# A change to a kernel

A Trainium2 kernel in Tile. Each change is traced through the code before it is run; then its result is given, and at the end why.

## The inputs

From the reference program:

~~~python
D_MODEL = 1024
BATCH = 1
SEQ = 256
DEPTH = 2
GRID_W = 64
CTX_LEN = 256
EPS = 1e-6
ROPE_BASE = 10000.0
Q_BLOCK = 128
MLA_HEADS = 8
MLA_Q_RANK = 256
MLA_KV_RANK = 256
MLA_NOPE = 64
MLA_ROPE = 32
MLA_V = 64
MLA_SCALE = (MLA_NOPE + MLA_ROPE) ** -0.5
DIFF_HEADS = 4
DIFF_DH = 64
SWA_HEADS = 8
SWA_KV_HEADS = 2
SWA_DH = 64
WINDOW = 128
SWA_BLOCK = WINDOW
D_FF = -(-8 * D_MODEL // (3 * 256)) * 256
N_BRANCH = 3
BRANCH_A = MLA_HEADS * MLA_V
BRANCH_B = DIFF_HEADS * 2 * DIFF_DH
BRANCH_C = SWA_HEADS * SWA_DH
KV_SPLITS = (MLA_KV_RANK, MLA_ROPE, 2 * DIFF_HEADS * DIFF_DH, DIFF_HEADS * 2 * DIFF_DH,
             SWA_KV_HEADS * SWA_DH, SWA_KV_HEADS * SWA_DH)
Q_SPLITS = (MLA_Q_RANK, 2 * DIFF_HEADS * DIFF_DH, SWA_HEADS * SWA_DH, N_BRANCH * D_MODEL)
KV_WIDTH = sum(KV_SPLITS)
IN_WIDTH = KV_WIDTH + sum(Q_SPLITS)
kernel_name = 'hybrid_mla_diff_swa_prefix_dit'
_drawn_inputs = setup_inputs
def setup_inputs(seed: int = 0) -> dict:
    key = jax.random.key(seed)
    ks = iter(jax.random.split(key, 32))
    L, D = DEPTH, D_MODEL
    def nrm(shape, std=1.0):
        return jax.random.normal(next(ks), shape, jnp.float32) * std
    def w(shape, fan_in, gain=1.0):
        return nrm(shape, gain * fan_in ** -0.5)
    def gain_vec(shape):
        return 1.0 + nrm(shape, 0.05)
    return {
        'x': nrm((BATCH, SEQ, D)),
        'c': nrm((BATCH, D)),
        'ctx': nrm((BATCH, CTX_LEN, D)),
        'c_ctx': nrm((D,)),
        'w_ada': w((L, D, 6 * D), D, 0.5),
        'b_ada': nrm((L, 6 * D), 0.05),
        'attn_pre_norm': gain_vec((L, D)),
        'attn_post_norm': gain_vec((L, D)),
        'ffn_pre_norm': gain_vec((L, D)),
        'ffn_post_norm': gain_vec((L, D)),
        'w_in': w((L, D, IN_WIDTH), D),
        'mla_q_norm': gain_vec((L, MLA_Q_RANK)),
        'w_uq': w((L, MLA_Q_RANK, MLA_HEADS * (MLA_NOPE + MLA_ROPE)), MLA_Q_RANK),
        'mla_kv_norm': gain_vec((L, MLA_KV_RANK)),
        'w_ukv': w((L, MLA_KV_RANK, MLA_HEADS * (MLA_NOPE + MLA_V)), MLA_KV_RANK),
        'diff_lambda': nrm((L, 4, DIFF_DH), 0.1),
        'diff_norm': gain_vec((L, 2 * DIFF_DH)),
        'swa_sink': nrm((L, SWA_HEADS), 0.5),
        'w_branch_a': w((L, BRANCH_A, D), BRANCH_A),
        'w_branch_b': w((L, BRANCH_B, D), BRANCH_B),
        'w_branch_c': w((L, BRANCH_C, D), BRANCH_C),
        'w_o': w((L, D, D), D),
        'w_gate_up': w((L, D, 2 * D_FF), D),
        'w_down': w((L, D_FF, D), D_FF),
    }
def setup_inputs(seed=0):
    import zlib
    import numpy as np
    out = dict(_drawn_inputs(seed))
    spreads = {}
    factors = {'ffn_post_norm': 2.788,
     'mla_q_norm': 8.0,
     'mla_kv_norm': 7.331,
     'diff_lambda': 6.965,
     'swa_sink': 200.0,
     'diff_norm': 8.0,
     'w_branch_c': 3.836}
    for name, (base, spread) in spreads.items():
        noise = np.random.default_rng([zlib.crc32(name.encode()), seed]).standard_normal(out[name].shape)
        drawn = base * np.exp(spread * noise) if base else spread * noise
        out[name] = jnp.asarray(drawn.astype(out[name].dtype))
    for name, factor in factors.items():
        out[name] = (out[name] * factor).astype(out[name].dtype)
    return out
~~~

## The kernel

This version passes the check below. Parts that the changes do not touch are left out, as marked.

~~~python
import math
from contextlib import ExitStack
import numpy as np
import concourse.bass as bass
import concourse.tile as tile
from concourse import mybir
from concourse._compat import with_exitstack
F32 = mybir.dt.float32
F32R = mybir.dt.float32r
BF16 = mybir.dt.bfloat16
AF = mybir.ActivationFunctionType
ALU = mybir.AluOpType
AX = mybir.AxisListType
PSUM = bass.MemoryType.PSUM
DRAM = bass.MemoryType.DRAM
P = 128
D = 1024
KD = D // P
NTOK = 256
DEPTH = 2
EPS = 1e-6
GRID_W = 64
ROPE_BASE = 10000.0
MLA_SCALE = 96.0 ** -0.5
DFF = 2816
NF = DFF // P
MASKED = -1.0e30
O_CKV, O_KR, O_DK, O_DV, O_SK, O_SV = 0, 256, 288, 800, 1312, 1440
O_CQ, O_DQ, O_SQ, O_G = 1568, 1824, 2336, 2848
CA = 128 + 2
CB = 256 * 5
def _angles(axis_dim):
    r = np.repeat(np.arange(NTOK // GRID_W, dtype=np.float32), GRID_W)
    col = np.tile(np.arange(GRID_W, dtype=np.float32), NTOK // GRID_W)
    e = -np.arange(0, axis_dim, 2, dtype=np.float32) / np.float32(axis_dim)
    inv = np.power(np.float64(ROPE_BASE), e.astype(np.float64)).astype(np.float32)
    return r[None, :] * inv[:, None], col[None, :] * inv[:, None]
def _rope_tables(d):
    ang = _angles(d // 2)
    n = d // 4
    c, s = [], []
    for a in ang:
        cs, sn = np.cos(a.astype(np.float64)), np.sin(a.astype(np.float64))
        c += [cs, cs]
        s += [-sn, sn]
    return np.concatenate(c).astype(np.float32), np.concatenate(s).astype(np.float32)
def _constants():
# ... lines 48 to 54 left out
    b[:, 0:256] = np.tile(c64, (2, 1))
    b[:, 256:512] = np.tile(s64, (2, 1))
# ... lines 57 to 64 left out
    def __init__(self, blocks, compute, tag=""):
        self.blocks, self.compute, self.tag = blocks, compute, tag
@with_exitstack
def trunk(ctx: ExitStack, tc: tile.TileContext, x, c, cx, c_ctx, w_ada, b_ada, attn_pre, attn_post,
# ... lines 69 to 71 left out
    cp = ctx.enter_context(tc.tile_pool(name="cp", bufs=1))
    wp = ctx.enter_context(tc.tile_pool(name="wp", bufs=2))
    bp = ctx.enter_context(tc.tile_pool(name="bp", bufs=1))
    sp = ctx.enter_context(tc.tile_pool(name="sp", bufs=2))
    pp = ctx.enter_context(tc.tile_pool(name="pp", bufs=1, space=PSUM))
    dp = ctx.enter_context(tc.tile_pool(name="dp", bufs=1, space=DRAM))
    ctx.enter_context(tc.manual_schedule())
    BANKS = {"g": 4, "S": 2, "T": 1, "V": 1}
    def bank(tag="g"):
        return pp.tile([P, 512], F32, tag=tag, bufs=BANKS[tag], name=f"ps{tag}")
    def s8(shape, dt, name):
        return bp.tile(shape, dt, tag="s8", bufs=11, name=name)
    def small(shape, name, bufs=3, dt=F32):
        return sp.tile(shape, dt, tag=name, bufs=bufs, name=name)
    def work():
        return sp.tile([P, 512], F32, tag="w2", bufs=7, name="work")
    ca = cp.tile([P, CA], F32, name="ca")
    nc.sync.dma_start(ca, const_a)
    ident, sel_f = ca[:, 0:128], ca[:, 128:130]
    vr = cp.tile([64, P], F32, name="vr")
    nc.vector.memset(vr, 0.0)
    VC, VAP, VFP, VQ, VKV, VDN = 0, 16, 32, 48, 52, 56
    nc.sync.dma_start(vr[VC:VC + 8], c.rearrange("o (t p) -> (o t) p", p=P))
    nc.sync.dma_start(vr[VC + 8:VC + 16], c_ctx.rearrange("(t p) -> t p", p=P))
    nc.gpsimd.dma_start(vr[VAP:VAP + 16], attn_pre.rearrange("l (t p) -> (l t) p", p=P))
    nc.gpsimd.dma_start(vr[VFP:VFP + 16], ffn_pre.rearrange("l (t p) -> (l t) p", p=P))
    nc.gpsimd.dma_start(vr[VQ:VQ + 4], q_norm.rearrange("l (t p) -> (l t) p", p=P))
    nc.gpsimd.dma_start(vr[VKV:VKV + 4], kv_norm.rearrange("l (t p) -> (l t) p", p=P))
    nc.gpsimd.dma_start(vr[VDN:VDN + 2], diff_norm)
    br = cp.tile([96, P], F32, name="br")
    nc.gpsimd.dma_start(br, b_ada.rearrange("l (t p) -> (l t) p", p=P))
    mhalf = cp.tile([P, 4], F32, name="mhalf")
    nc.gpsimd.memset(mhalf, -0.5)
    ones = cp.tile([P, P], F32, name="ones")
    nc.gpsimd.memset(ones, 1.0)
    def split_into(hi, lo, src, scale=None):
        if scale is None:
            nc.scalar.copy(hi, src)
            nc.vector.tensor_tensor(lo, src, hi.bitcast(F32), ALU.subtract)
        else:
            nc.scalar.activation(hi, src, AF.Copy, scale=scale)
            nc.vector.scalar_tensor_tensor(lo, src, scale, hi.bitcast(F32), ALU.mult, ALU.subtract)
    NHL, NRAW = 3, 3
    units, flat, state = [], [], {"load": 0, "split": 0, "next": 0}
    def W(src, k, n, scale=None, keep=False, pieces=None):
        return {"src": pieces or [src], "k": k, "n": n, "scale": scale, "keep": keep}
    def add(blocks, compute, tag=""):
        u = Unit(blocks, compute, tag)
        units.append(u)
        for b in blocks:
            b["unit"] = u
            flat.append(b)
    def do_load(b):
        r = wp.tile([P, 1024], F32, tag="raw", bufs=NRAW, name="raw")
        b["raw"] = r[:, :b["k"] * b["n"]].rearrange("p (k n) -> p k n", k=b["k"])
        off = 0
        for s in b["src"]:
            n = s.shape[-1]
            nc.sync.dma_start(b["raw"][:, :, off:off + n], s.rearrange("(k p) n -> p k n", p=P))
            off += n
    def do_split(b):
        k, n = b["k"], b["n"]
        if b["keep"]:
            hl = s8([P, 2, 1024], F32R, "kept")
        else:
            hl = wp.tile([P, 2, 1024], F32R, tag="hl", bufs=NHL, name="hl")
        b["parts"] = [hl[:, i, :k * n].rearrange("p (k n) -> p k n", k=k) for i in range(2)]
        split_into(b["parts"][0], b["parts"][1], b.pop("raw"), b["scale"])
# ... lines 140 to 158 left out
    def run_unit():
        u = units[state["next"]]
        state["next"] += 1
        idx = flat.index(u.blocks[0]) if u.blocks else None
        if u.blocks:
            ahead(idx + len(u.blocks), sum(not b["keep"] for b in u.blocks), 2)
        yield from u.compute(*[b["parts"] for b in u.blocks])
    fill = {"D": None, "n": 0.0, "acc": 0.0}
    def fillers(cost):
        if fill["D"] is None:
            return
        fill["acc"] += cost * fill["n"]
        while fill["acc"] > 0:
            v = next(fill["D"], None)
            if v is None:
                fill["D"] = None
                return
            fill["acc"] -= v
    def flush():
        if fill["D"] is not None:
            for _ in fill["D"]:
                pass
        fill.update(D=None, acc=0.0)
    def start_fill(gen, rate):
        flush()
        fill.update(D=gen, n=rate, acc=0.0)
    def drive(n, side=None, ratio=1.0):
        acc = 0.0
        for _ in range(n):
            for cost in run_unit():
                fillers(cost)
                acc += cost * ratio
                while side is not None and acc > 0:
                    v = next(side, None)
                    if v is None:
                        side = None
                    else:
                        acc -= v
        if side is not None:
            for _ in side:
                pass
    def mm3(ps, a, b, asl, bsl, ks, first=True, last=True):
        for i, k in enumerate(ks):
            st, en = first and i == 0, last and i == len(ks) - 1
            nc.tensor.matmul(ps, lhsT=asl(a[0], k), rhs=bsl(b[0], k), start=st, stop=False)
            nc.tensor.matmul(ps, lhsT=asl(a[0], k), rhs=bsl(b[1], k), start=False, stop=False)
            nc.tensor.matmul(ps, lhsT=asl(a[1], k), rhs=bsl(b[0], k), start=False, stop=en)
            n = 1
            for s in ps.shape[1:]:
                n *= s
            yield 3 * n / 2400
    def now(gen):
        for _ in gen:
            pass
    def full(w, k):
        return w[:, k, :]
    def tok(t):
        return lambda w, k: w[:, k, t * P:(t + 1) * P]
    def cols(a, b):
        return lambda w, k: w[:, k, a:b]
    def rsqrt(ss, n, eps_n):
        r = small([P, n], f"rs{n}")
        nc.vector.tensor_scalar(r, ss, eps_n, None, ALU.add)
        o = small([P, n], f"rq{n}")
        nc.gpsimd.tensor_tensor(o, r, mhalf[:, :n], ALU.pow)
        return o
    def sumsq(src, ss):
        j = work().bitcast(BF16)[:, :src.shape[-1]]
        nc.scalar.activation(j, src, AF.Square, accum_out=ss)
    vt = cp.tile([P, 64], F32, name="vt")
    siluc = cp.tile([P, 32, KD], F32, name="siluc")
    nc.gpsimd.memset(siluc, 0.0)
    ps_ = bank("V")
    nc.tensor.transpose(ps_[:, :64], vr, ident[:64, :64])
    nc.vector.tensor_copy(vt, ps_[:, :64])
    nc.scalar.activation(siluc[:, 0:2, :], vt[:, VC:VC + 16].rearrange("p (s t) -> p s t", s=2), AF.Silu)
    bt = cp.tile([P, 96], F32, name="bt")
    ps_ = bank("V")
    nc.tensor.transpose(ps_[:, :96], br, ident[:96, :96])
    nc.vector.tensor_copy(bt, ps_[:, :96])
    mods = {}
    def mod_finish(l, kind, q, m, pv):
        ns = pv.shape[-1]
        o = l * 48 + kind * 8 + 2 * q
        b = bt[:, o:o + 2].rearrange("p (f o) -> p f o", o=1).to_broadcast([P, 2, ns])
        mq = m[:, 2 * q:2 * q + 2, :ns]
        nc.vector.tensor_tensor(mq, pv, b, ALU.add)
        if kind in (1, 4):
            off = (VAP if kind == 1 else VFP) + 8 * l + 2 * q
            w = vt[:, off:off + 2].rearrange("p (f o) -> p f o", o=1).to_broadcast([P, 2, ns])
            nc.vector.scalar_tensor_tensor(mq, mq, 1.0, w, ALU.add, ALU.mult)
            nc.vector.tensor_scalar(mq, mq, 32.0, None, ALU.mult)
    def mod_tile(kind):
        return cp.tile([P, KD, 2], F32, tag=f"mod{kind}", name=f"mod{kind}")
    def ada_dve(l, kind, ns):
        gate = kind in (2, 5)
        m = bp.tile([P, 2, D], F32, tag="gw", bufs=1, name="gw") if gate else mod_tile(kind)
        mods[l, kind] = m
        src = w_ada[l]
        def raw(q, h):
            w = sp.tile([P, 4, 256], F32, tag="xt", bufs=2, name="aw")
            c0 = kind * D + q * 256
            nc.sync.dma_start(w, src[h * 512:(h + 1) * 512, c0:c0 + 256].rearrange("(k p) n -> p k n", p=P))
            return w
        nxt = raw(0, 0)
        for q in range(4):
            acc = sp.tile([P, 2, 256], F32, tag="acc", bufs=1, name="acc")
            if gate:
                bw = sp.tile([P, 2, 256], F32, tag="bw", bufs=1, name="bw")
                post = attn_post if kind == 2 else ffn_post
                c0 = kind * D + q * 256
                nc.gpsimd.dma_start(bw[:, 0], b_ada[l:l + 1, c0:c0 + 256].to_broadcast([P, 256]))
                nc.gpsimd.dma_start(bw[:, 1], post[l:l + 1, q * 256:(q + 1) * 256].to_broadcast([P, 256]))
            for h in range(2):
                w = nxt
                if (q, h) != (3, 1):
                    nxt = raw(q + h, 1 - h)
                for k in range(4):
                    for s in range(ns):
                        sc = siluc[:, s, 4 * h + k:4 * h + k + 1]
                        if h == 0 and k == 0:
                            nc.vector.tensor_scalar(acc[:, s], w[:, k], sc, None, ALU.mult)
                        else:
                            nc.vector.scalar_tensor_tensor(acc[:, s], w[:, k], sc, acc[:, s], ALU.mult, ALU.add)
                    yield 0.34 * ns
            ps = bank("T")
            if gate:
                for s in range(ns):
                    nc.tensor.matmul(ps[:, s * 256:(s + 1) * 256], lhsT=ones, rhs=acc[:, s], start=True, stop=True)
                pv = ps[:, :256 * ns].rearrange("p (s n) -> p s n", s=ns)
                mq = m[:, :ns, q * 256:(q + 1) * 256]
                nc.vector.tensor_tensor(mq, pv, bw[:, 0:1].to_broadcast([P, ns, 256]), ALU.add)
                for s in range(ns):
                    nc.vector.scalar_tensor_tensor(mq[:, s], mq[:, s], 32.0, bw[:, 1], ALU.mult, ALU.mult)
            else:
                for f in range(2):
                    for s in range(ns):
                        nc.tensor.matmul(ps[:, f * ns + s:f * ns + s + 1], lhsT=acc[:, s, f * P:(f + 1) * P],
                                         rhs=ones[:, 0:1], start=True, stop=True)
                mod_finish(l, kind, q, m, ps[:, :2 * ns].rearrange("p (f s) -> p f s", s=ns))
            yield 0.3
    def chain(*gens):
        for g in gens:
            yield from g
    cur = {}
    for t in range(4):
        src = cx if t < 2 else x
        cur[t] = src[0, (t % 2) * P:(t % 2 + 1) * P, :]
    def hT_tiles():
        return [bp.tile([P, KD, 512], F32R, tag="hT", bufs=2, name="hT") for _ in range(2)]
    def load_x(t):
        xt = sp.tile([P, D], F32, tag="xt", bufs=2, name="xt")
        nc.gpsimd.dma_start(xt, cur[t])
        return xt
    def normed(xt):
        ss = small([P, 1], "ssn")
        sumsq(xt, ss)
        r = rsqrt(ss, 1, D * EPS)
        xn = []
        for b in range(2):
            xn.append(work())
            nc.vector.tensor_scalar(xn[b], xt[:, b * 512:(b + 1) * 512], r, None, ALU.mult)
        return xn
    def transposed(xn, tag="T"):
        ps = bank(tag)
        for k in range(4):
            nc.tensor.transpose(ps[:, k * P:(k + 1) * P], xn[:, k * P:(k + 1) * P], ident)
        return ps.rearrange("p (k n) -> p k n", k=4)
    def modulate_T(xn, t, hT, col, ms, mb):
        s = 1 if t < 2 else 0
        for b in range(2):
            pv = transposed(xn[b])
            f = work().rearrange("p (k n) -> p k n", k=4)
            ks = slice(4 * b, 4 * b + 4)
            if b == 0:
                nc.vector.tensor_tensor(f, pv, ms[:, ks, s:s + 1].to_broadcast([P, 4, P]), ALU.mult)
                nc.gpsimd.tensor_tensor(f, f, mb[:, ks, s:s + 1].to_broadcast([P, 4, P]), ALU.add)
            else:
                for k in range(4):
                    nc.scalar.activation(f[:, k, :], pv[:, k, :], AF.Identity,
                                         scale=ms[:, 4 + k, s:s + 1], bias=mb[:, 4 + k, s:s + 1])
            split_into(hT[0][:, ks, col:col + P], hT[1][:, ks, col:col + P], f)
            yield 0.43
    def add_residual(t, ys, ss, gw, xt):
        s = 1 if t < 2 else 0
        for h in range(2):
            if (t, h) not in ss:
                ss[t, h] = small([P, 1], "ssy", bufs=8)
                sumsq(ys[h], ss[t, h])
        sm = small([P, 1], "smy")
        nc.vector.tensor_scalar(sm, ss[t, 0], ss[t, 1], D * EPS, ALU.add, ALU.add)
        r = small([P, 1], "ry")
        nc.gpsimd.tensor_tensor(r, sm, mhalf[:, :1], ALU.pow)
        for h, y in enumerate(ys):
            hs = slice(h * 512, (h + 1) * 512)
            yt = work()
            nc.vector.scalar_tensor_tensor(yt, y, r, gw[:, s, hs], ALU.mult, ALU.mult)
            (nc.gpsimd if h == 0 else nc.vector).tensor_tensor(xt[:, hs], xt[:, hs], yt, ALU.add)
    zT = [s8([P, 4, 512], F32, "zT") for _ in range(2)]
    xts = [load_x(0), load_x(1)]
    aws = {}
    def ada_load(kind, q):
        w = s8([P, 2, 4, 256], F32, "aw")
        for h in range(2):
            nc.sync.dma_start(w[:, h], w_ada[0, h * 512:(h + 1) * 512, kind * D + q * 256:kind * D + (q + 1) * 256]
                              .rearrange("(k p) n -> p k n", p=P))
        aws[kind, q] = w
    for q in range(4):
        for kind in (1, 0):
            ada_load(kind, q)
    cb = cp.tile([P, CB], F32, name="cb")
    nc.gpsimd.dma_start(cb, const_b)
    c64, s64 = cb[:, 0:256], cb[:, 256:512]
    c32, s32 = cb[:, 768:1024], cb[:, 1024:1280]
    identr = cp.tile([P, P], F32R, name="identr")
    nc.vector.tensor_copy(identr, ident)
    maskr = cp.tile([P, 2, P], F32R, name="maskr")
    nc.vector.tensor_copy(maskr, cb[:, 512:768].rearrange("p (a b) -> p a b", a=2))
    sink = cp.tile([P, DEPTH * 8], F32, name="sink")
    nc.gpsimd.dma_start(sink, swa_sink.rearrange("l h -> (l h)").rearrange("(o n) -> o n", o=1).to_broadcast([P, DEPTH * 8]))
    nsink = cp.tile([P, DEPTH * 8], F32, name="nsink")
    nc.vector.tensor_scalar(nsink, sink, -1.0, None, ALU.mult)
    for t in range(4):
        xn = normed(xts[t])
        if t < 2:
            xts.append(load_x(t + 2))
        for b in range(2):
            pv = transposed(xn[b], "g")
            dst = zT[b][:, :, t * P:(t + 1) * P]
            if b:
                nc.scalar.copy(dst, pv)
            else:
                nc.vector.tensor_copy(dst, pv)
    hT = hT_tiles()
    mods[0, 1], mods[0, 0] = mod_tile(1), mod_tile(0)
    for q in range(4):
        for kind in (1, 0):
            w = aws[kind, q]
            ps = bank("S")
            for k in range(KD):
                j = 32 * (k % 4)
                nc.tensor.matmul(ps[j:j + 32, :256], lhsT=siluc[:, :, k], rhs=w[:, k // 4, k % 4, :], start=k < 4, stop=k >= 4)
            asb = work()[:, :256]
            nc.vector.tensor_copy(asb, ps[:, :256])
            ps = bank("V")
            for f in range(2):
                nc.tensor.matmul(ps[:, 2 * f:2 * f + 2], lhsT=asb[:, f * P:(f + 1) * P], rhs=sel_f, start=True, stop=True)
            mod_finish(0, kind, q, mods[0, kind], ps[:, :4].rearrange("p (f s) -> p f s", s=2))
        for k in (2 * q, 2 * q + 1):
            f = work()
            for s in range(2):
                cs = slice(256 * (1 - s), 256 * (2 - s))
                nc.vector.tensor_scalar(f[:, cs], zT[k // 4][:, k % 4, cs], mods[0, 1][:, k, s:s + 1], mods[0, 0][:, k, s:s + 1],
                                        ALU.mult, ALU.add)
            split_into(hT[0][:, k], hT[1][:, k], f)
    SH16 = [i ^ 16 for i in range(32)]
    SH8 = [i ^ 8 for i in range(32)]
    def rope(dst, ps, rows, cos, sin, mask):
        n = ps.shape[-1]
        sh = sp.tile([P, 256], F32, tag="rsh", bufs=2, name="rsh")[rows, :n]
        t1 = sp.tile([P, 256], F32, tag="rt1", bufs=2, name="rt1")[rows, :n]
        nc.vector.stream_shuffle(sh, ps, mask)
        nc.vector.tensor_tensor(t1, ps, cos[rows], ALU.mult)
        nc.gpsimd.tensor_tensor(sh, sh, sin[rows], ALU.mult)
        nc.gpsimd.tensor_tensor(dst, t1, sh, ALU.add)
    def attend(steps):
        n = len(steps)
        for j in range(n + 4):
            if 0 <= j - 4 < n:
                steps[j - 4].get("F", lambda: None)()
            if j < n:
                steps[j]["S"]()
            if 0 <= j - 1 < n:
                steps[j - 1]["E"]()
            yield steps[j]["cost"][0] if j < n else 0.2
            if 0 <= j - 2 < n and "T" in steps[j - 2]:
                steps[j - 2]["T"]()
                yield steps[j - 2]["cost"][1]
            if 0 <= j - 3 < n and "V" in steps[j - 3]:
                steps[j - 3]["V"]()
                yield steps[j - 3]["cost"][2]
    def softmax_exp(st, ps, nk, sm, nm, floor=None):
        nc.vector.tensor_reduce(nm, ps[:, :nk], AX.X, ALU.max, negate=True)
        if floor is not None:
            nc.vector.tensor_scalar(nm, nm, floor, None, ALU.min)
        st["p"] = work()
        nc.scalar.activation(st["p"][:, :nk], ps[:, :nk], AF.Exp, bias=nm, accum_out=sm)
    def p_T(st, nk, act):
        pt = bank("T")
        for k in range(nk // P):
            nc.tensor.transpose(pt[:, k * P:(k + 1) * P], st["p"][:, k * P:(k + 1) * P], ident)
        st["pT"] = work()
        if act:
            nc.scalar.copy(st["pT"][:, :nk], pt[:, :nk])
        else:
            nc.vector.tensor_copy(st["pT"][:, :nk], pt[:, :nk])
    def weigh(st, nk, av, v):
        n = nk // P
        for k in range(n):
            nc.tensor.matmul(av, lhsT=st["pT"][:, k * P:(k + 1) * P], rhs=v(k), start=k == 0, stop=k == n - 1)
    def out_T(o, f, oT, qts, scale=None):
        pt = bank("T")
        for i, t in enumerate(qts):
            nc.tensor.transpose(pt[:, i * P:(i + 1) * P], o[:, t], ident)
        n = P * len(qts)
        split_into(oT[0][:, f, 512 - n:512], oT[1][:, f, 512 - n:512], pt[:, :n], scale)
    L = [{} for _ in range(DEPTH)]
    L[0]["hT"] = hT
    def head64_steps(l, env, bn, qk, v, floor, mask):
        qts, nq = env["qts"], len(env["qts"])
        steps = []
        for h in range(8):
            hs = {}
            for i, t in enumerate(qts):
                nk = 256 if t < 2 else 512
                st = {"cost": (nk * 4 / 2400, nk / P * 0.107, nk / P * 0.107)}
                def S(st=st, h=h, t=t, nk=nk, i=i, hs=hs):
                    if i == 0:
                        hs["sm"], hs["nm"] = small([P, 4], "sm"), small([P, 4], "nm")
                    st["ps"] = bank("S")
                    q, k = qk(h, t, nk)
                    m = mask(t)
                    nc.tensor.matmul(st["ps"][:, :nk], lhsT=q, rhs=k, start=True, stop=m is None)
                    if m is not None:
                        nc.tensor.matmul(st["ps"][:, m[0] * P:(m[0] + 1) * P], lhsT=identr, rhs=maskr[:, m[1], :], start=False, stop=True)
                def E(st=st, h=h, nk=nk, i=i, hs=hs):
                    softmax_exp(st, st["ps"], nk, hs["sm"][:, i:i + 1], hs["nm"][:, i:i + 1], floor and floor(h))
                def T(st=st, nk=nk, i=i):
                    p_T(st, nk, i % 2)
                def V(st=st, h=h, nk=nk, i=i, hs=hs):
                    if i == 0:
                        hs["av"] = bank("V")
                    weigh(st, nk, hs["av"][:, i * 64:(i + 1) * 64], lambda k: v(h, k))
                    if i < nq - 1:
                        return
                    if floor is not None:
                        es = small([P, 4], "es")
                        nc.scalar.activation(es[:, :nq], hs["nm"][:, :nq], AF.Exp, bias=sink[:, l * 8 + h:l * 8 + h + 1])
                        nc.vector.tensor_tensor(hs["sm"][:, :nq], hs["sm"][:, :nq], es[:, :nq], ALU.add)
                    rs = small([P, 4], "rsm")
                    nc.vector.reciprocal(rs[:, :nq], hs["sm"][:, :nq])
                    if h % 2 == 0:
                        env["o", bn] = work().rearrange("p (t e) -> p t e", e=P)
                    nc.vector.tensor_tensor(env["o", bn][:, qts[0]:4, (h % 2) * 64:(h % 2 + 1) * 64],
                                            hs["av"][:, :64 * nq].rearrange("p (t e) -> p t e", e=64),
                                            rs[:, :nq].rearrange("p (t o) -> p t o", o=1).to_broadcast([P, nq, 64]), ALU.mult)
                st.update(S=S, E=E, T=T, V=V)
                if h % 2 and i == nq - 1:
                    st["F"] = lambda h=h: out_T(env["o", bn], h // 2, env["oT", bn], qts)
                steps.append(st)
        return steps
    def diff_steps(l, env):
        qts, nq = env["qts"], len(env["qts"])
        steps = []
# ... lines 513 to 520 left out
                    def S(st=st, h=h, t=t, nk=nk, m=m):
                        rows = slice(64 * m, 64 * m + 64)
                        st["ps"] = bank("S")
                        nc.tensor.matmul(st["ps"][:, :nk], lhsT=env["dqT"][rows, h, t * P:(t + 1) * P], rhs=env["dkT"][rows, h, 0:nk],
                                         start=True, stop=True)
                    def E(st=st, nk=nk, m=m, pair=pair):
                        if m == 0:
                            pair["sm"] = small([P, 2], "sm2")
                        softmax_exp(st, st["ps"], nk, pair["sm"][:, m:m + 1], small([P, 1], "nmd", bufs=4))
                        if m == 0:
                            return
                        rs = small([P, 2], "rsd")
                        nc.vector.reciprocal(rs, pair["sm"])
                        nc.vector.tensor_tensor(rs[:, 1:2], rs[:, 1:2], env["lam"], ALU.mult)
                        p0, p1 = pair[0]["p"], pair[1]["p"]
                        nc.vector.tensor_scalar(p1[:, :nk], p1[:, :nk], rs[:, 1:2], None, ALU.mult)
                        nc.vector.scalar_tensor_tensor(p1[:, :nk], p0[:, :nk], rs[:, 0:1], p1[:, :nk], ALU.mult, ALU.subtract)
                    st.update(S=S, E=E)
                    if m == 1:
                        def T(st=st, nk=nk):
                            p_T(st, nk, 1)
# ... lines 542 to 561 left out
    def mixers(l):
# ... lines 563 to 565 left out
        NQ = 512 - TQ0
        qts = env["qts"] = [2, 3] if last else [0, 1, 2, 3]
        wl = w_in[l]
        def norm_T(ps, n, t, dst, wcol, extra=None):
            ss = small([P, 1], "ssn")
            sumsq(ps[:, :256], ss)
# ... lines 572 to 590 left out
        def kr_out(t, ps):
            dst = env["krT"][64:96, t * P:(t + 1) * P]
            if t < 2:
                nc.scalar.copy(dst, ps)
            else:
                cs = slice((t - 2) * P, (t - 1) * P)
                rope(dst, ps, slice(64, 96), c32[:, cs], s32[:, cs], SH8)
        def two_part(tag):
            t_ = s8([P, 2, 2, 512], F32R, tag)
            return [t_[:, 0], t_[:, 1]]
        CK = ((0, 3), (3, 6), (6, 8))
        def later(gens):
            for g in gens:
                next(g, None)
# ... lines 605 to 623 left out
            def ckv1(*parts):
                env["ckvT"], env["krT"] = two_part("ckvT"), s8([P, 512], F32, "krT")
                for t in range(4):
                    ps = bank()
                    for j, (k0, k1) in enumerate(CK):
                        yield from mm3(ps[:, :288], [a[:, k0:k1] for a in env["hT"]], parts[j], tok(t), full, range(k1 - k0), j == 0, j == 2)
                    env["nt", t] = norm_T(ps, 288, t, env["ckvT"], 2, kr_out)
                    next(env["nt", t])
                    if t:
                        next(env["nt", t - 1])
            add([W(wl[k0 * P:k1 * P, 0:288], k1 - k0, 288) for k0, k1 in CK], ckv1, "ckv")
        def cq(*parts):
            env["cqT"] = two_part("cqT")
            for i, t in enumerate(qts):
                ps = bank()
                for j in range(2):
                    yield from mm3(ps[:, :256], [a[:, 4 * j:4 * j + 4] for a in env["hT"]], parts[j], tok(t), full, range(4), j == 0, j == 1)
                env["nq", t] = norm_T(ps, 256, t, env["cqT"], 0)
                next(env["nq", t])
                next(env["nt", 3] if i == 0 else env["nq", qts[i - 1]])
        add([W(wl[512 * j:512 * j + 512, O_CQ:O_CQ + 256], 4, 256) for j in range(2)], cq, "cq")
        def proj_T(parts, dst, n0, do_scale=None):
            ps = bank()
            n = 512 - n0
            yield from mm3(ps[:, :n], parts, env["hT"], full, cols(n0, 512), range(KD))
            if n0 == 0:
                nc.scalar.copy(dst[:, 0:256], ps[:, 0:256])
            rope(dst[:, 256:512], ps[:, n - 256:n], slice(0, P), c64, s64, SH16)
        def dkq(name, i, n0):
            def f(parts):
                if i == 0:
                    env[name] = s8([P, 4, 512], F32, name)
                yield from proj_T(parts, env[name][:, i, :], n0)
                if name == "dkT" and i == 0:
                    next(env["nq", 3])
            return f
# ... lines 660 to 678 left out
        def uq(g):
            def f(parts):
                qT = env["qT", g] = s8([P, 4, 512], F32, "qT")
                for h in range(4):
                    ps = bank()
                    yield from mm3(ps[:96, :NQ], parts, env["cqT"], cols(h * 96, (h + 1) * 96), cols(TQ0, 512), range(2))
                    if not last:
                        nc.scalar.copy(qT[0:96, h, 0:256], ps[0:96, 0:256])
                    nc.scalar.copy(qT[0:64, h, 256:512], ps[0:64, NQ - 256:NQ])
                    rope(qT[64:96, h, 256:512], ps[64:96, NQ - 256:NQ], slice(64, 96), c32, s32, SH8)
            return f
# ... lines 690 to 694 left out
        def sk(parts):
            env["sx"] = s8([P, 2, 512], F32, "sx")
            yield from proj_T(parts, env["sx"][:, 0], 0)
        def sv(parts):
            ps = bank()
            yield from mm3(ps, parts, env["hT"], full, full, range(KD))
            vT = work()
            nc.scalar.copy(vT, ps)
            env["vT"] = vT
        def sv_T():
            pt = bank()
            for t in range(4):
                nc.tensor.transpose(pt[:, t * P:(t + 1) * P], env["vT"][:, t * P:(t + 1) * P], ident)
            nc.scalar.copy(env["sx"][:, 1], pt)
        add([W(wl[:, O_SK:O_SK + P], KD, P)], sk, "sk")
        add([W(wl[:, O_SV:O_SV + P], KD, P)], sv, "sv")
        def sq(i):
            def f(parts):
                if i == 0:
                    env["sqT"] = s8([P, 4, 512], F32, "sqT")
                yield from proj_T(parts, env["sqT"][:, i, :], TQ0)
                if i == 0:
                    sv_T()
            return f
# ... lines 719 to 722 left out
            def f(parts):
                if j == 0:
                    env["dv"] = s8([P, 4, 512], F32, "dv")
                    env["pv"] = [bank() for _ in range(4)]
                for t in range(4):
                    yield from mm3(env["pv"][t], [a[:, 2 * j:2 * j + 2] for a in env["hT"]], parts, tok(t), full, range(2), j == 0, j == 3)
                    if j == 3:
                        if t % 2:
                            nc.scalar.copy(env["dv"][:, t], env["pv"][t])
                        else:
                            nc.vector.tensor_copy(env["dv"][:, t], env["pv"][t])
# ... lines 734 to 736 left out
        def gate(i):
            def f(parts):
                ps = bank()
                yield from mm3(ps[:, :NQ], parts, env["hT"], full, cols(TQ0, 512), range(KD))
                env["gt", i % 2] = work()[:, :NQ]
                nc.scalar.activation(env["gt", i % 2], ps[:, :NQ], AF.Tanh, scale=0.5)
            return f
# ... lines 744 to 786 left out
        def post(t):
            xt = env["xt"][t]
            add_residual(t, env["y", t], {}, mods[l, 2], xt)
            xd = dp.tile([P, D], F32, name=f"xd{l}_{t}")
# ... lines 791 to 803 left out
        def gu(i, g):
            def f(parts):
                ps = env["gu", g] = bank()
                yield from mm3(ps[:, :NQ], parts, env["hF"], full, cols(0, NQ), range(KD))
                if g:
                    gu_out(i, env["gu", 0], env["gu", 1])
            return f
        def gu_first(*parts):
            h = NQ // 2
            pss = [bank() for _ in range(4)]
            for hf in range(2):
                for j in range(4):
                    yield from mm3(pss[j][:, hf * h:hf * h + h], parts[j], env["hF"], full, cols(hf * h, hf * h + h), range(KD))
                    if hf and j % 2:
                        gu_out(j // 2, pss[j - 1], pss[j])
        def gu_out(i, pg, pu):
            if i % 2 == 0:
                env["aT"] = s8([P, 2, 2, 512], F32R, "aT")
            aT = env["aT"]
            sg = work()[:, :NQ]
            nc.scalar.activation(sg, pg[:, :NQ], AF.Silu)
            nc.vector.tensor_tensor(sg, sg, pu[:, :NQ], ALU.mult)
            split_into(aT[:, i % 2, 0, :NQ], aT[:, i % 2, 1, :NQ], sg)
            env["a", i] = [aT[:, i % 2, j, :] for j in range(2)]
        for i in range(NF):
            for g in range(2):
                add([W(w_gu[l][:, DFF * g + P * i:DFF * g + P * (i + 1)], KD, P)], gu(i, g), "gu")
        KO = 14
        def down(hf, k):
            def f(parts):
                if k == 0:
                    for t, tag in zip(qts, "gggg" if hf == 0 else "TSSV"):
                        env["y", t, hf] = bank(tag)
                for i, t in enumerate(qts):
                    for j in range(2):
                        yield from mm3(env["y", t, hf], [a[:, i * P:(i + 1) * P] for a in env["a", k + j]],
                                       [w[:, j, :] for w in parts], lambda w, k_: w, lambda w, k_: w, [0], k + j == 0,
                                       hf == 0 and k + j == NF - 1)
                if hf == 0 and k == NF - 2:
                    env["ssy"] = {}
                    for t in qts:
                        env["ssy"][t, 0] = small([P, 1], "ssy", bufs=8)
                        sumsq(env["y", t, 0], env["ssy"][t, 0])
            return f
        def down_last(t):
            def f(*parts):
                i = qts.index(t)
                if i == 0:
                    env["dl"] = parts
                    env["xt"] = {q: load_x(q) for q in qts[:2]}
                for k in range(KO, NF):
                    yield from mm3(env["y", t, 1], [a[:, i * P:(i + 1) * P] for a in env["a", k]],
                                   [w[:, k % 2, :] for w in env["dl"][(k - KO) // 2]], lambda w, k_: w, lambda w, k_: w, [0],
                                   False, k == NF - 1)
                env["ch", t] = post2(t)
                next(env["ch", t])
            return f
        def post2(t):
            xt = env["xt"][t]
            add_residual(t, [env["y", t, 0], env["y", t, 1]], env["ssy"], mods[l, 5], xt)
            i = qts.index(t)
            if last:
                nc.sync.dma_start(out[0, (t - 2) * P:(t - 1) * P, :], xt)
                yield 0
                return
            if t >= 2:
                xd = dp.tile([P, D], F32, name=f"xe{l}_{t}")
                nc.gpsimd.dma_start(xd, xt)
                cur[t] = xd
            xn = normed(xt)
            if i + 2 < len(qts):
                env["xt"][qts[i + 2]] = load_x(qts[i + 2])
            if i == 0:
                L[l + 1]["hT"] = hT_tiles()
            yield 0
            yield from modulate_T(xn, t, L[l + 1]["hT"], t * P, mods[l + 1, 1], mods[l + 1, 0])
        for hf in range(2):
            for k in range(0, NF if hf == 0 else KO, 2):
                add([W(w_dn[l][k * P:(k + 2) * P, hf * 512:(hf + 1) * 512], 2, 512)], down(hf, k), "dn")
        blocks = [W(w_dn[l][k * P:(k + 2) * P, 512:1024], 2, 512, keep=True) for k in range(KO, NF, 2)]
        for t in qts:
            add(blocks if t == qts[0] else [], down_last(t), "dl")
    def prepare(l):
        env = L[l]
        lam_init = 0.8 - 0.6 * math.exp(-0.3 * l)
        dl = work()[:, :256].rearrange("p (a b) -> p a b", a=4)
        nc.gpsimd.dma_start(dl, diff_lambda[l:l + 1].to_broadcast([P, 4, 64]))
        dpr = work()[:, :128].rearrange("p (a b) -> p a b", a=2)
        nc.vector.tensor_tensor(dpr, dl[:, 0::2, :], dl[:, 1::2, :], ALU.mult)
        dsm = small([P, 2], "dsm", bufs=1)
        nc.vector.tensor_reduce(dsm, dpr, AX.X, ALU.add)
        dex = small([P, 2], "dex", bufs=1)
        nc.scalar.activation(dex, dsm, AF.Exp)
        lam = env["lam"] = small([P, 1], "lam", bufs=2)
        nc.vector.tensor_scalar(lam, dex[:, 0:1], dex[:, 1:2], lam_init, ALU.subtract, ALU.add)
        dnw = env["dnw"] = small([P, 1], "dnw", bufs=2)
        nc.vector.tensor_scalar(dnw, vt[:, VDN + l:VDN + l + 1], (1.0 - lam_init) * math.sqrt(128.0), None, ALU.mult)
        qnw = env["qnw"] = small([P, 4], "qnw", bufs=2)
        nc.vector.tensor_scalar(qnw[:, 0:2], vt[:, VQ + 2 * l:VQ + 2 * l + 2], 16.0 * MLA_SCALE, None, ALU.mult)
        nc.vector.tensor_scalar(qnw[:, 2:4], vt[:, VKV + 2 * l:VKV + 2 * l + 2], 16.0, None, ALU.mult)
    for l in range(DEPTH):
        prepare(l)
        mixers(l)
    def oT_tiles(env, bn):
        env["oT", bn] = [s8([P, 4, 512], F32R, "oT") for _ in range(2)]
    def count(tags):
        n = state["next"]
        while n < len(units) and units[n].tag in tags:
            n += 1
        return n - state["next"]
    for l in range(DEPTH):
        env = L[l]
        last = l == DEPTH - 1
        qts = env["qts"]
        if l == 0:
            drive(count(("ckv", "cq")))
            start_fill(chain(ada_dve(0, 4, 2), ada_dve(0, 3, 2), ada_dve(0, 2, 2)), 0.25)
        else:
            prev = L[l - 1]["ch", 3]
            def tail_chain():
                yield from prev
            drive(1, tail_chain(), 0.2)
            drive(1)
            start_fill(ada_dve(1, 2, 1), 0.1)
        drive(count(("dk",)) + 2)
        oT_tiles(env, "a")
        f1 = count(("ukv", "uq", "dq", "sk", "sv", "sq", "dv"))
        mla = head64_steps(l, env, "a", lambda h, t, nk: (env["qT", h // 4][0:96, h % 4, t * P:(t + 1) * P],
                                                        env["kT", h // 4][0:96, h % 4, 0:nk]),
                           lambda h, k: env["mv"][:, k, h * 64:(h + 1) * 64], None, lambda t: None)
        drive(f1, attend(mla), 0.55)
        oT_tiles(env, "b")
        drive(12, attend(diff_steps(l, env)), 0.65)
        oT_tiles(env, "c")
        def swa_qk(h, t, nk):
            rows = slice(64 * (h // 4), 64 * (h // 4) + 64)
            return env["sqT"][rows, h % 4, t * P:(t + 1) * P], env["sx"][rows, 0, 0:nk]
        swa = head64_steps(l, env, "c", swa_qk, lambda h, k: env["sx"][:, 1, k * P + 64 * (h // 4):k * P + 64 * (h // 4) + 64],
                           lambda h: nsink[:, l * 8 + h:l * 8 + h + 1], lambda t: {2: (3, 0), 3: (2, 1)}.get(t))
        drive(12, attend(swa), 0.7)
        drive(12)
        flush()
        for i, t in enumerate(qts):
            side = L[l]["ch", qts[i - 1]] if i else None
            def delayed(g, n):
                for _ in range(n):
                    yield 0.2
                yield from g
            drive(1, delayed(side, 7) if side else None, 0.25)
        if not last:
            start_fill(chain(ada_dve(0, 5, 2), ada_dve(1, 1, 2), ada_dve(1, 0, 2), ada_dve(1, 4, 1), ada_dve(1, 3, 1)), 0.3)
        else:
            start_fill(ada_dve(1, 5, 1), 0.1)
        for _ in env["ch", qts[-1]]:
            pass
        drive(count(("gu",)))
        drive(NF // 2)
        flush()
        drive(count(("dn",)))
        for i, t in enumerate(qts):
            side = None
            drive(1)
            if not last and i >= 1:
                for _ in env["ch", qts[i - 1]]:
                    pass
    for _ in L[DEPTH - 1]["ch", 3]:
        pass
_INS = ["x", "c", "ctx", "c_ctx", "w_ada", "b_ada", "attn_pre_norm", "attn_post_norm", "ffn_pre_norm",
        "ffn_post_norm", "w_in", "mla_q_norm", "w_uq", "mla_kv_norm", "w_ukv", "diff_lambda", "diff_norm",
        "swa_sink", "w_branch_a", "w_branch_b", "w_branch_c", "w_o", "w_gate_up", "w_down"]
def kernel(**inputs):
# ... lines 975 to 978 left out
    for name, a in [(n, inputs[n]) for n in _INS] + list(zip(("const_a", "const_b"), _constants())):
        a = np.ascontiguousarray(a)
        arrays[f"in_{name}"] = a
        args.append(nc.dram_tensor(f"in_{name}", a.shape, mybir.dt.from_np(a.dtype), kind="ExternalInput").ap())
    args.append(nc.dram_tensor("out_x", (1, NTOK, D), F32, kind="ExternalOutput").ap())
# ... lines 984 to 988 left out
~~~

## The check

Each version is built for the chip and then run in the instruction-level simulator with its race detector on. The run must end, and the outputs must be finite and agree with the reference within bounds. A version can fail by a data race, a semaphore race, a deadlock, NaN or inf, wrong values, a read of memory that it has not written, or a refusal by the build. The simulator fills memory that was never written with NaN and refuses most reads of bytes that still belong to an earlier tile. Tile gives a tile its slot at its first write; tiles of one tag take their slots in the order in which the code first writes them, while other ready work may be reordered; a deadlock over slots is found when the kernel is built.

## Change 1, to the kernel above

~~~diff
--- before.py
+++ after.py
@@ -88,18 +88,19 @@
     ca = cp.tile([P, CA], F32, name="ca")
     nc.sync.dma_start(ca, const_a)
     ident, sel_f = ca[:, 0:128], ca[:, 128:130]
+    vc = cp.tile([16, P], F32, name="vc")
+    nc.scalar.dma_start(vc[0:8], c.rearrange("o (t p) -> (o t) p", p=P))
+    nc.scalar.dma_start(vc[8:16], c_ctx.rearrange("(t p) -> t p", p=P))
     vr = cp.tile([64, P], F32, name="vr")
     nc.vector.memset(vr, 0.0)
-    VC, VAP, VFP, VQ, VKV, VDN = 0, 16, 32, 48, 52, 56
-    nc.sync.dma_start(vr[VC:VC + 8], c.rearrange("o (t p) -> (o t) p", p=P))
-    nc.sync.dma_start(vr[VC + 8:VC + 16], c_ctx.rearrange("(t p) -> t p", p=P))
-    nc.gpsimd.dma_start(vr[VAP:VAP + 16], attn_pre.rearrange("l (t p) -> (l t) p", p=P))
+    VAP, VFP, VQ, VKV, VDN = 0, 16, 32, 36, 40
+    br = cp.tile([96, P], F32, name="br")
+    nc.scalar.dma_start(br, b_ada.rearrange("l (t p) -> (l t) p", p=P))
+    nc.scalar.dma_start(vr[VAP:VAP + 16], attn_pre.rearrange("l (t p) -> (l t) p", p=P))
     nc.gpsimd.dma_start(vr[VFP:VFP + 16], ffn_pre.rearrange("l (t p) -> (l t) p", p=P))
     nc.gpsimd.dma_start(vr[VQ:VQ + 4], q_norm.rearrange("l (t p) -> (l t) p", p=P))
     nc.gpsimd.dma_start(vr[VKV:VKV + 4], kv_norm.rearrange("l (t p) -> (l t) p", p=P))
     nc.gpsimd.dma_start(vr[VDN:VDN + 2], diff_norm)
-    br = cp.tile([96, P], F32, name="br")
-    nc.gpsimd.dma_start(br, b_ada.rearrange("l (t p) -> (l t) p", p=P))
     mhalf = cp.tile([P, 4], F32, name="mhalf")
     nc.gpsimd.memset(mhalf, -0.5)
     ones = cp.tile([P, P], F32, name="ones")
@@ -225,17 +226,19 @@
     def sumsq(src, ss):
         j = work().bitcast(BF16)[:, :src.shape[-1]]
         nc.scalar.activation(j, src, AF.Square, accum_out=ss)
-    vt = cp.tile([P, 64], F32, name="vt")
     siluc = cp.tile([P, 32, KD], F32, name="siluc")
     nc.gpsimd.memset(siluc, 0.0)
     ps_ = bank("V")
-    nc.tensor.transpose(ps_[:, :64], vr, ident[:64, :64])
-    nc.vector.tensor_copy(vt, ps_[:, :64])
-    nc.scalar.activation(siluc[:, 0:2, :], vt[:, VC:VC + 16].rearrange("p (s t) -> p s t", s=2), AF.Silu)
+    nc.tensor.transpose(ps_[:, :16], vc, ident[:16, :16])
+    nc.scalar.activation(siluc[:, 0:2, :], ps_[:, :16].rearrange("p (s t) -> p s t", s=2), AF.Silu)
+    vt = cp.tile([P, 64], F32, name="vt")
     bt = cp.tile([P, 96], F32, name="bt")
-    ps_ = bank("V")
-    nc.tensor.transpose(ps_[:, :96], br, ident[:96, :96])
-    nc.vector.tensor_copy(bt, ps_[:, :96])
+    def vectors():
+        ps_ = bank("V")
+        nc.tensor.transpose(ps_[:, :96], br, ident[:96, :96])
+        nc.tensor.transpose(ps_[:, 128:192], vr, ident[:64, :64])
+        nc.vector.tensor_copy(bt, ps_[:, :96])
+        nc.vector.tensor_copy(vt, ps_[:, 128:192])
     mods = {}
     def mod_finish(l, kind, q, m, pv):
         ns = pv.shape[-1]
@@ -281,6 +284,8 @@
                         else:
                             nc.vector.scalar_tensor_tensor(acc[:, s], w[:, k], sc, acc[:, s], ALU.mult, ALU.add)
                     yield 0.34 * ns
+            yield 0.7
+            yield 0.7
             ps = bank("T")
             if gate:
                 for s in range(ns):
@@ -354,8 +359,8 @@
             yt = work()
             nc.vector.scalar_tensor_tensor(yt, y, r, gw[:, s, hs], ALU.mult, ALU.mult)
             (nc.gpsimd if h == 0 else nc.vector).tensor_tensor(xt[:, hs], xt[:, hs], yt, ALU.add)
+    xts = [sp.tile([P, D], F32, tag="xt", bufs=2, name="xt") for _ in range(2)] + [s8([P, D], F32, "xs") for _ in range(2)]
     zT = [s8([P, 4, 512], F32, "zT") for _ in range(2)]
-    xts = [load_x(0), load_x(1)]
     aws = {}
     def ada_load(kind, q):
         w = s8([P, 2, 4, 256], F32, "aw")
@@ -363,47 +368,52 @@
             nc.sync.dma_start(w[:, h], w_ada[0, h * 512:(h + 1) * 512, kind * D + q * 256:kind * D + (q + 1) * 256]
                               .rearrange("(k p) n -> p k n", p=P))
         aws[kind, q] = w
+    for t in range(4):
+        nc.sync.dma_start(xts[t], cur[t])
+        if t == 1:
+            ada_load(1, 0)
     for q in range(4):
         for kind in (1, 0):
-            ada_load(kind, q)
+            if (kind, q) != (1, 0):
+                if q < 3:
+                    ada_load(kind, q)
     cb = cp.tile([P, CB], F32, name="cb")
     nc.gpsimd.dma_start(cb, const_b)
     c64, s64 = cb[:, 0:256], cb[:, 256:512]
     c32, s32 = cb[:, 768:1024], cb[:, 1024:1280]
     identr = cp.tile([P, P], F32R, name="identr")
-    nc.vector.tensor_copy(identr, ident)
     maskr = cp.tile([P, 2, P], F32R, name="maskr")
-    nc.vector.tensor_copy(maskr, cb[:, 512:768].rearrange("p (a b) -> p a b", a=2))
     sink = cp.tile([P, DEPTH * 8], F32, name="sink")
     nc.gpsimd.dma_start(sink, swa_sink.rearrange("l h -> (l h)").rearrange("(o n) -> o n", o=1).to_broadcast([P, DEPTH * 8]))
     nsink = cp.tile([P, DEPTH * 8], F32, name="nsink")
-    nc.vector.tensor_scalar(nsink, sink, -1.0, None, ALU.mult)
-    for t in range(4):
-        xn = normed(xts[t])
-        if t < 2:
-            xts.append(load_x(t + 2))
-        for b in range(2):
-            pv = transposed(xn[b], "g")
-            dst = zT[b][:, :, t * P:(t + 1) * P]
-            if b:
-                nc.scalar.copy(dst, pv)
-            else:
-                nc.vector.tensor_copy(dst, pv)
     hT = hT_tiles()
     mods[0, 1], mods[0, 0] = mod_tile(1), mod_tile(0)
-    for q in range(4):
-        for kind in (1, 0):
-            w = aws[kind, q]
-            ps = bank("S")
-            for k in range(KD):
-                j = 32 * (k % 4)
-                nc.tensor.matmul(ps[j:j + 32, :256], lhsT=siluc[:, :, k], rhs=w[:, k // 4, k % 4, :], start=k < 4, stop=k >= 4)
-            asb = work()[:, :256]
-            nc.vector.tensor_copy(asb, ps[:, :256])
-            ps = bank("V")
-            for f in range(2):
-                nc.tensor.matmul(ps[:, 2 * f:2 * f + 2], lhsT=asb[:, f * P:(f + 1) * P], rhs=sel_f, start=True, stop=True)
-            mod_finish(0, kind, q, mods[0, kind], ps[:, :4].rearrange("p (f s) -> p f s", s=2))
+    def first_norm():
+        for t in range(4):
+            xn = normed(xts[t])
+            for b in range(2):
+                pv = transposed(xn[b], "g")
+                dst = zT[b][:, :, t * P:(t + 1) * P]
+                if b:
+                    nc.scalar.copy(dst, pv)
+                else:
+                    nc.vector.tensor_copy(dst, pv)
+            yield
+    def ada_mm(kind, q):
+        w = aws.pop((kind, q))
+        ps = bank("S")
+        for k in range(KD):
+            j = 32 * (k % 4)
+            nc.tensor.matmul(ps[j:j + 32, :256], lhsT=siluc[:, :, k], rhs=w[:, k // 4, k % 4, :], start=k < 4, stop=k >= 4)
+        asb = work()[:, :256]
+        nc.vector.tensor_copy(asb, ps[:, :256])
+        return asb
+    def ada_sel(kind, q, asb):
+        ps = bank("V")
+        for f in range(2):
+            nc.tensor.matmul(ps[:, 2 * f:2 * f + 2], lhsT=asb[:, f * P:(f + 1) * P], rhs=sel_f, start=True, stop=True)
+        mod_finish(0, kind, q, mods[0, kind], ps[:, :4].rearrange("p (f s) -> p f s", s=2))
+    def first_modulate(q):
         for k in (2 * q, 2 * q + 1):
             f = work()
             for s in range(2):
@@ -411,6 +421,31 @@
                 nc.vector.tensor_scalar(f[:, cs], zT[k // 4][:, k % 4, cs], mods[0, 1][:, k, s:s + 1], mods[0, 0][:, k, s:s + 1],
                                         ALU.mult, ALU.add)
             split_into(hT[0][:, k], hT[1][:, k], f)
+    def start():
+        fn = first_norm()
+        next(fn)
+        for q in range(4):
+            a1 = ada_mm(1, q)
+            if q == 0:
+                vectors()
+                next(fn)
+                prepare(0)
+                prepare(1)
+            a0 = ada_mm(0, q)
+            ada_sel(1, q, a1)
+            if q == 0:
+                next(fn)
+                for kind in (1, 0):
+                    ada_load(kind, 3)
+            ada_sel(0, q, a0)
+            if q == 0:
+                next(fn)
+            first_modulate(q)
+            if q:
+                drive(1)
+        nc.vector.tensor_copy(identr, ident)
+        nc.vector.tensor_copy(maskr, cb[:, 512:768].rearrange("p (a b) -> p a b", a=2))
+        nc.vector.tensor_scalar(nsink, sink, -1.0, None, ALU.mult)
     SH16 = [i ^ 16 for i in range(32)]
     SH8 = [i ^ 8 for i in range(32)]
     def rope(dst, ps, rows, cos, sin, mask):
@@ -423,9 +458,9 @@
         nc.gpsimd.tensor_tensor(dst, t1, sh, ALU.add)
     def attend(steps):
         n = len(steps)
-        for j in range(n + 4):
-            if 0 <= j - 4 < n:
-                steps[j - 4].get("F", lambda: None)()
+        for j in range(n + 5):
+            if 0 <= j - 5 < n:
+                steps[j - 5].get("F", lambda: None)()
             if j < n:
                 steps[j]["S"]()
             if 0 <= j - 1 < n:
@@ -902,7 +937,6 @@
         nc.vector.tensor_scalar(qnw[:, 0:2], vt[:, VQ + 2 * l:VQ + 2 * l + 2], 16.0 * MLA_SCALE, None, ALU.mult)
         nc.vector.tensor_scalar(qnw[:, 2:4], vt[:, VKV + 2 * l:VKV + 2 * l + 2], 16.0, None, ALU.mult)
     for l in range(DEPTH):
-        prepare(l)
         mixers(l)
     def oT_tiles(env, bn):
         env["oT", bn] = [s8([P, 4, 512], F32R, "oT") for _ in range(2)]
@@ -916,15 +950,16 @@
         last = l == DEPTH - 1
         qts = env["qts"]
         if l == 0:
+            start()
             drive(count(("ckv", "cq")))
-            start_fill(chain(ada_dve(0, 4, 2), ada_dve(0, 3, 2), ada_dve(0, 2, 2)), 0.25)
+            start_fill(chain(ada_dve(0, 4, 2), ada_dve(0, 3, 2), ada_dve(0, 2, 2)), 0.38)
         else:
             prev = L[l - 1]["ch", 3]
             def tail_chain():
                 yield from prev
             drive(1, tail_chain(), 0.2)
             drive(1)
-            start_fill(ada_dve(1, 2, 1), 0.1)
+            start_fill(ada_dve(1, 2, 1), 0.2)
         drive(count(("dk",)) + 2)
         oT_tiles(env, "a")
         f1 = count(("ukv", "uq", "dq", "sk", "sv", "sq", "dv"))
@@ -951,9 +986,9 @@
                 yield from g
             drive(1, delayed(side, 7) if side else None, 0.25)
         if not last:
-            start_fill(chain(ada_dve(0, 5, 2), ada_dve(1, 1, 2), ada_dve(1, 0, 2), ada_dve(1, 4, 1), ada_dve(1, 3, 1)), 0.3)
+            start_fill(chain(ada_dve(0, 5, 2), ada_dve(1, 1, 2), ada_dve(1, 0, 2), ada_dve(1, 4, 1), ada_dve(1, 3, 1)), 0.5)
         else:
-            start_fill(ada_dve(1, 5, 1), 0.1)
+            start_fill(ada_dve(1, 5, 1), 0.2)
         for _ in env["ch", qts[-1]]:
             pass
         drive(count(("gu",)))
~~~

### Trace

1. Hunks in order.
   - Setup: new cp tile `vc` [16,128]. `c`, `c_ctx`, `b_ada` and `attn_pre` now load on the ACT queue. Offsets VAP..VDN become 0, 16, 32, 36, 40.
   - Transposes: `vc` through bank V straight into the Silu. `bt` and `vt` move into `vectors()`, sharing one V bank (columns 0:96 and 128:192).
   - `ada_dve`: two extra yields before `bank("T")`.
   - x loads: two `xt` tiles and two s8 tiles `xs`, on the sync queue. `ada_load` for q=3 is deferred.
   - First norm, ada matmuls, modulation, `prepare`, `identr`, `maskr` and `nsink` move into functions run by `start()`, with `drive(1)` inside.
   - `attend`: F moves from j-4 to j-5, over n+5 trips.
   - Fill rates rise: 0.25→0.38, 0.1→0.2, 0.3→0.5, 0.1→0.2.

2. Vector rows. `vr` gets 0:16, 16:32, 32:36, 36:40 and 40:42, disjoint and inside 64; the memset covers 42..63. Readers use `VFP + 8*l + 2*q` (at most 16+8+6+2=32), `VQ+2l`, `VKV+2l` and `VDN+l`, which match. `vc` rows 0:8 are c and 8:16 are c_ctx, so the Silu view "p (s t)" keeps s=0 for c. Every row of `vc` is written. ACT may issue plain DMAs.

3. `vectors()`. Transposing `br` [96,128] with `ident[:96,:96]` gives 96 columns; `vr` gives 64 columns at 128:192. Does the second transpose's clearing of bits harm the first? The Trainium skill's PSUM page says such a clear drops written bits, not data, and nothing accumulates here. Both copies follow in the same tile, so the values stand. The Silu reads PSUM on ScalarE in fp32 and writes SBUF, which is legal.

4. Who writes `bt` and `vt` before their readers? At q=0 the order is `ada_mm(1,0)`, `vectors()`, `next(fn)`, `prepare(0)`, `prepare(1)`, `ada_mm(0,0)`, `ada_sel(1,0)`. `mod_finish` and `prepare` both come after `vectors()`. The Python names `prepare` and `drive` exist when `start()` is called.

5. `fn` trips: t=0 before the loop, t=1 after `ada_mm(1,0)`, t=2 after `ada_sel(1,0)`, t=3 after `ada_sel(0,0)`. `first_modulate(0)` comes after, so all four column blocks of zT[0] and zT[1] exist. There are four `next` calls for four yields, so StopIteration never arises.

6. s8 slots (11), by first write: aw(1,0), xs2, xs3, aw(0,0), aw(1,1), aw(0,1), aw(1,2), aw(0,2) make 8. zT adds two for 10, aw(1,3) makes 11, aw(0,3) makes 12. Does the twelfth find a slot? `ada_load(kind, 3)` is written after `ada_mm(1,0)`, `ada_mm(0,0)` and `normed(xts[2])`, so three tiles have had their last read in earlier code. None of those reads needs a later sync DMA. No cycle. `aws` holds both q=3 entries before `ada_mm(1,3)`.

7. work slots (7). `a1` lives across j, xn0, xn1 of t=1, four tiles of the two `prepare` calls, and `a0`. At most `a1` plus three or so are live at once, since each other tile's readers come in earlier code. Slots come from a free pool, so `a1` does not pin a rotation. The two x tiles tagged `xt` are last read at t=1, before any `ada_dve` raw tile. `dsm` and `dex` (bufs=1) are read before the second `prepare` writes them.

8. PSUM. S has two banks: a1's and a0's are each emptied by the copy following. V has one: Silu's, then `vectors`, then each `ada_sel`, all consumed on the spot. "g" is used by `transposed(xn[b], "g")` only during `fn`, finished before the first `drive(1)`. ckv units holding four g banks across drives meet no other g user in `start()`.

9. `drive(1)` at q=1, 2, 3. hT rows written by then are k 0..3, 0..5, 0..7. `CK = ((0, 3), (3, 6), (6, 8))` needs up to 2, 5 and 7, an exact fit if layer 0 has one ckv unit per chunk. The layer-0 ckv lines are left out, so this is not settled from print. `count(("ckv","cq"))` starts from `state["next"]`, so the rest is not run twice. `kr_out` reads `c32` from `cb`, whose DMA is already issued.

10. `identr`, `maskr` and `nsink` are written after those three units. Printed readers are `head64_steps` S and the swa floor, both later. Printed transposes use `ident`. norm_T's middle is left out. `qnw` is ready from q=0. Whether `mixers` reads `lam`, `dnw` or `qnw` while it builds units, now before `prepare`, lies in omitted lines; printed closures read env when run.

11. `attend`. Does F read an overwritten `env["o", bn]`? F for step s (odd head, last i) now runs at j=s+5. The next head pair replaces `o` in V of step s+nq, at j=s+nq+3. With nq=4 that is s+7. With nq=2 it is s+5, the same trip, but F is called at its head and V at its tail, so the old tile is read first. The last F is at j=n+4, inside range(n+5). Work count: inside T there are p(j-1), p(j-2), pT(j-2), pT(j-3) and o, 5 tiles as in steady state; with two `gt` that is 7. The later F never adds a second `o`. Diff steps are partly left out; a rewrite of `o` at s+2 would run V at s+5, again after F.

12. `ada_dve` yields. Across them only `acc`, `bw` and the prefetched raw live, and T is taken afterwards and consumed before the next yield. One ns=2 call costs 4*(5.44+0.3)=22.96 before and 28.56 now; rates rise by more, so fills end sooner, and every fill still ends in `flush()` before the consumers (`post`, `down_last`, next layer). `gw` and `mod*` with one buffer keep the same order between layers.

13. Space. Only `vc` grows, 512 B. Bytes: cp before 10816; wp 12288+24576=36864; bp 90112+32768+8192=131072; sp large tiles 8192+14336+2048+2048+4096=30720; printed smalls 53*32=1696. The sum is 211168, and 211680 with `vc`, against about 208 KiB. About 1,200 B remain for small tiles in omitted lines, each tag with three buffers costing 96 B. Several such tags fit, though the total cannot be closed.

14. Weighing. No printed line gives a fault. The riskiest new access is the ckv read of hT inside `start()`, closed on the visible side by `if q: drive(1)` after `first_modulate(q)` matching CK. Residual risks are the omitted ckv unit split, an eager read of `prepare` results in `mixers`, and the tight space. The forecast is that the version passes.

Verdict before the run: it passes the check (chance of passing: 80 in 100).

### Result

The version passed the check.

## Why change 1 passed

A near version read memory that it had not written, or went out of bounds:

~~~text
RuntimeError: Attempt to read data for sbuf tensor vt_97 (id: 13) accessed memory that's uninitialized
~~~

From that version to this one:

~~~diff
--- before.py
+++ after.py
@@ -430,4 +430,6 @@
                 vectors()
                 next(fn)
+                prepare(0)
+                prepare(1)
             a0 = ada_mm(0, q)
             ada_sel(1, q, a1)
@@ -936,5 +938,4 @@
         nc.vector.tensor_scalar(qnw[:, 2:4], vt[:, VKV + 2 * l:VKV + 2 * l + 2], 16.0, None, ALU.mult)
     for l in range(DEPTH):
-        prepare(l)
         mixers(l)
     def oT_tiles(env, bn):
@@ -952,5 +953,5 @@
             start()
             drive(count(("ckv", "cq")))
-            start_fill(chain(ada_dve(0, 4, 2), ada_dve(0, 3, 2), ada_dve(0, 2, 2)), 0.25)
+            start_fill(chain(ada_dve(0, 4, 2), ada_dve(0, 3, 2), ada_dve(0, 2, 2)), 0.38)
         else:
             prev = L[l - 1]["ch", 3]
@@ -959,5 +960,5 @@
             drive(1, tail_chain(), 0.2)
             drive(1)
-            start_fill(ada_dve(1, 2, 1), 0.1)
+            start_fill(ada_dve(1, 2, 1), 0.2)
         drive(count(("dk",)) + 2)
         oT_tiles(env, "a")
@@ -986,7 +987,7 @@
             drive(1, delayed(side, 7) if side else None, 0.25)
         if not last:
-            start_fill(chain(ada_dve(0, 5, 2), ada_dve(1, 1, 2), ada_dve(1, 0, 2), ada_dve(1, 4, 1), ada_dve(1, 3, 1)), 0.3)
+            start_fill(chain(ada_dve(0, 5, 2), ada_dve(1, 1, 2), ada_dve(1, 0, 2), ada_dve(1, 4, 1), ada_dve(1, 3, 1)), 0.5)
         else:
-            start_fill(ada_dve(1, 5, 1), 0.1)
+            start_fill(ada_dve(1, 5, 1), 0.2)
         for _ in env["ch", qts[-1]]:
             pass
~~~

The easiest break is the read of `vt` by `prepare`. Its `dnw` and `qnw` lines read `vt[:, VDN + l:VDN + l + 1]`, `vt[:, VQ + 2 * l:...]` and `vt[:, VKV + 2 * l:...]`. The change takes the write of `vt` out of the straight-line setup and puts it in `vectors()`, which runs only when `start()` is called from the layer loop.

In the near version `for l in range(DEPTH):` still called `prepare(l)` before `mixers(l)`, so those reads were emitted ahead of `nc.vector.tensor_copy(vt, ps_[:, 128:192])`. The message names `vt_97` as uninitialized. It does not name the reader; the likely one is the first `vt` operand in `prepare`.

Here `prepare(0)` and `prepare(1)` stand after `vectors()` at q == 0, and `mod_finish` reads `bt` and `vt` only from `ada_sel(1, q, a1)` onward. The kernel before the change had the copy in the setup, which protected the early `prepare(l)`.

The deciding rule comes from the check and the message: a read emitted before the write finds unwritten bytes. The fill-rate edits have no bearing on it.

On a chip. No chip run of this version is shown, and a pass in the simulator leaves that open.

The trace in hindsight. The forecast was right. Step 4 decided it, placing `vectors()` before both `prepare` calls and `mod_finish`; step 14 nevertheless ranked the ckv read of hT as riskiest.

Step 9, "an exact fit": the rows written are 0..3, 0..5 and 0..7 against needs of 2, 5 and 7, so the first drive has a spare row.

Step 12, "only `acc`, `bw` and the prefetched raw live": `m` also lives, partly filled from q=1.

The sums in steps 6, 12 and 13 recount correctly. Steps 8, 9, 10 and 13 leaned on omitted lines; the pass settles for the simulator the doubts over ckv units, an early read in `mixers`, and space.

To carry over. When a tile's write moves from straight-line setup into a function called later, list every reader of that tile, including helpers still called at the old place, and check that each is emitted after the new call.
